# A change to a kernel

A Trainium2 kernel in Tile. Each change is traced through the code before it is run; then its result is given, and at the end why.

## The inputs

From the reference program:

~~~python
D_MODEL = 1024
BATCH = 1
SEQ = 1024
DEPTH = 1
FOX_HEAD_DIM = 64
FOX_HEADS = (D_MODEL // 2) // FOX_HEAD_DIM
FOX_WIDTH = FOX_HEADS * FOX_HEAD_DIM
RET_HEAD_DIM = 128
RET_HEADS = (D_MODEL - FOX_WIDTH) // RET_HEAD_DIM
RET_WIDTH = RET_HEADS * RET_HEAD_DIM
MIX_WIDTH = FOX_WIDTH + RET_WIDTH
D_FF = 256 * int(math.ceil(8 * D_MODEL / 3 / 256))
CONV_WIDTH = 3
Q_BLOCK = 128
RET_CHUNK = 128
ROPE_BASE = 10000.0
LN_EPS = 1e-5
GN_EPS = 1e-6
ALPHA = (2 * DEPTH) ** 0.25
BETA = (8 * DEPTH) ** -0.25
IN_SIZES = [FOX_WIDTH, FOX_WIDTH, FOX_WIDTH, FOX_HEADS,
            RET_WIDTH, RET_WIDTH, RET_WIDTH, RET_WIDTH]
IN_COLS = sum(IN_SIZES)
IN_SPLITS = [int(v) for v in np.cumsum(IN_SIZES)[:-1]]
kernel_name = "fox_retnet_hymba_deepnorm_adaln_layer"
_drawn_inputs = setup_inputs
def setup_inputs(seed: int = 0) -> dict:
    key = jax.random.key(seed)
    ks = jax.random.split(key, 16)
    f32 = jnp.float32
    x = jax.random.normal(ks[0], (BATCH, SEQ, D_MODEL), f32)
    c = jax.random.normal(ks[1], (BATCH, D_MODEL), f32)
    w_ada = jax.random.normal(ks[2], (DEPTH, D_MODEL, 6 * D_MODEL), f32) * D_MODEL ** -0.5
    b_ada = 0.01 * jax.random.normal(ks[3], (DEPTH, 6 * D_MODEL), f32)
    col_scale = np.ones((IN_COLS,), np.float32)
    fv0 = 2 * FOX_WIDTH
    col_scale[fv0:fv0 + FOX_WIDTH] = BETA
    rv0 = 3 * FOX_WIDTH + FOX_HEADS + 2 * RET_WIDTH
    col_scale[rv0:rv0 + RET_WIDTH] = BETA
    w_in = (jax.random.normal(ks[4], (DEPTH, D_MODEL, IN_COLS), f32)
            * D_MODEL ** -0.5 * jnp.asarray(col_scale))
    b_f = 2.0 + 0.1 * jax.random.normal(ks[5], (DEPTH, FOX_HEADS), f32)
    w_out = jax.random.normal(ks[6], (DEPTH, MIX_WIDTH, D_MODEL), f32) * MIX_WIDTH ** -0.5 * BETA
    ln1_g = 1.0 + 0.02 * jax.random.normal(ks[7], (DEPTH, D_MODEL), f32)
    ln1_b = 0.02 * jax.random.normal(ks[8], (DEPTH, D_MODEL), f32)
    w_up = jax.random.normal(ks[9], (DEPTH, D_MODEL, 2 * D_FF), f32) * D_MODEL ** -0.5 * BETA
    conv_w = jax.random.normal(ks[10], (DEPTH, CONV_WIDTH, 2 * D_FF), f32) * CONV_WIDTH ** -0.5
    conv_b = 0.02 * jax.random.normal(ks[11], (DEPTH, 2 * D_FF), f32)
    w_down = jax.random.normal(ks[12], (DEPTH, D_FF, D_MODEL), f32) * D_FF ** -0.5 * BETA
    ln2_g = 1.0 + 0.02 * jax.random.normal(ks[13], (DEPTH, D_MODEL), f32)
    ln2_b = 0.02 * jax.random.normal(ks[14], (DEPTH, D_MODEL), f32)
    return {"x": x, "c": c, "w_ada": w_ada, "b_ada": b_ada, "w_in": w_in,
            "b_f": b_f, "w_out": w_out, "ln1_g": ln1_g, "ln1_b": ln1_b,
            "w_up": w_up, "conv_w": conv_w, "conv_b": conv_b, "w_down": w_down,
            "ln2_g": ln2_g, "ln2_b": ln2_b}
def setup_inputs(seed=0):
    import zlib
    import numpy as np
    out = dict(_drawn_inputs(seed))
    spreads = {}
    factors = {'b_ada': 8.0,
     'b_f': 64.0,
     'ln1_g': 7.872,
     'ln1_b': 8.283,
     'conv_b': 8.0,
     'ln2_g': 7.517,
     'ln2_b': 7.871}
    for name, (base, spread) in spreads.items():
        noise = np.random.default_rng([zlib.crc32(name.encode()), seed]).standard_normal(out[name].shape)
        drawn = base * np.exp(spread * noise) if base else spread * noise
        out[name] = __import__('jax').numpy.asarray(drawn.astype(out[name].dtype))
    for name, factor in factors.items():
        out[name] = (out[name] * factor).astype(out[name].dtype)
    return out
~~~

## The kernel

This version passes the check below. Parts that the changes do not touch are left out, as marked.

~~~python
from contextlib import ExitStack
import concourse.bass as bass
import concourse.tile as tile
from concourse import mybir
from concourse.masks import make_identity
from concourse._compat import with_exitstack
F32 = mybir.dt.float32
F32R = mybir.dt.float32r
BF16 = mybir.dt.bfloat16
I32 = mybir.dt.int32
AF = mybir.ActivationFunctionType
ALU = mybir.AluOpType
P = 128
S = 1024
D = 1024
NT = S // P
ND = D // P
FH = 8
RH = 4
DFF = 2816
NFF = DFF // P
ALPHA = 2.0 ** 0.25
LN_EPS = 1e-5
GN_EPS = 1e-6
BIG = 1e30
# ... lines 26 to 50 left out
):
    nc = tc.nc
    PS = bass.MemoryType.PSUM
    cp = ctx.enter_context(tc.tile_pool(name="cp", bufs=1))
    sp = ctx.enter_context(tc.tile_pool(name="sp", bufs=1))
    dp = ctx.enter_context(tc.tile_pool(name="dp", bufs=1, space=bass.MemoryType.DRAM))
    NB = {"H": 16, "VM": 10, "R": 3, "X": 16, "S": 2, "T": 4}
    def slot(tag, shape, dtype, name):
        return sp.tile(shape, dtype, tag=tag, bufs=NB[tag], name=name)
    def tmp(shape, dtype, name):
        return sp.tile(shape, dtype, tag="T", bufs=4, name=name)
    def small(shape, name):
        return sp.tile(shape, F32, tag="s", bufs=24, name=name)
    def f(ap):
        return ap.bitcast(F32)
    ident = cp.tile([P, P], F32, tag="ident", name="ident")
    make_identity(nc, ident)
    identb = cp.tile([P, P], BF16, tag="identb", name="identb")
    nc.vector.tensor_copy(identb, ident)
    epsc = cp.tile([P, 1], F32, tag="epsc", name="epsc")
    nc.vector.memset(epsc, LN_EPS)
    ones = cp.tile([P, P], F32, tag="ones", name="ones")
    nc.vector.memset(ones, 1.0)
    maskb = cp.tile([P, P], BF16, tag="maskb", name="maskb")
# ... lines 75 to 79 left out
    tri = cp.tile([P, P], F32, tag="tri", name="tri")
# ... lines 81 to 85 left out
    cs = cp.tile([P, ND], F32, tag="cs", name="cs")
    nc.sync.dma_start(cs, cT)
    bcol = cp.tile([P, 4, ND], F32, tag="bcol", name="bcol")
    nc.sync.dma_start(bcol, b_cols)
    cse = small([P, ND], "cse")
    nc.scalar.activation(cse, cs, AF.Exp, scale=-1.0)
# ... lines 92 to 98 left out
    mod2 = cp.tile([P, 2, ND], F32, tag="mod2", name="mod2")
    g_row = cp.tile([P, D], F32, tag="g_row", name="g_row")
    def rsqrt(y, t, n, name):
        nc.vector.tensor_scalar(
            out=y.bitcast(I32), in0=t.bitcast(I32), scalar1=-0.5,
            scalar2=float(0x5F3759DF), op0=ALU.mult, op1=ALU.add,
        )
        w = small([P, n], f"w{name}")
        for _ in range(3):
            if n == 1:
                nc.vector.scalar_tensor_tensor(
                    out=w, in0=y, scalar=t, in1=y, op0=ALU.mult, op1=ALU.mult
                )
            else:
                nc.vector.tensor_tensor(out=w, in0=y, in1=y, op=ALU.mult)
                nc.vector.tensor_tensor(out=w, in0=w, in1=t, op=ALU.mult)
            nc.vector.tensor_scalar(
                out=w, in0=w, scalar1=-0.5, scalar2=1.5, op0=ALU.mult, op1=ALU.add
            )
            nc.vector.tensor_tensor(out=y, in0=y, in1=w, op=ALU.mult)
    ps = ctx.enter_context(tc.tile_pool(name="ps", bufs=1, space=PS))
    def bank2(name):
        return ps.tile([P, 1024], F32, tag="A", bufs=2, name=name)
    def bank(name):
        return ps.tile([P, 512], F32, tag="B", bufs=4, name=name)
    def bcast_rows(src, n):
        return bass.AP(tensor=src.tensor, offset=src.offset, ap=[[0, P], [1, n]])
    gates = dp.tile([2, D], F32, tag="gates", name="gates")
    def mod_part(m, k, st):
        if k == 0:
            st["acc"] = slot("VM", [P, D], F32, f"macc{m}")
        acc = st["acc"]
        a = st["a"]
        if k == 0:
            nc.vector.tensor_scalar(
                out=acc, in0=a, scalar1=cs[:, 0:1], scalar2=None, op0=ALU.mult
            )
        else:
            nc.vector.scalar_tensor_tensor(
                out=acc, in0=a, scalar=cs[:, k:k + 1], in1=acc,
                op0=ALU.mult, op1=ALU.add,
            )
    def mod_end(m, acc):
        if m < 2:
# ... lines 143 to 148 left out
            nc.vector.tensor_tensor(
                out=mod2[:, m, :], in0=pt[:, :ND], in1=bcol[:, 2 + m, :], op=ALU.add
            )
            return
        row = slot("R", [1, D], F32, f"grow{m}")
        nc.sync.dma_start(row, b_rows[m - 2:m - 1, :])
        for n in range(2):
            sl = slice(n * 512, (n + 1) * 512)
            pt = bank(f"mr{m}_{n}")
            nc.tensor.matmul(pt[0:1, :], ones[:, 0:1], acc[:, sl], start=True, stop=True)
            nc.vector.tensor_tensor(
                out=row[:, sl], in0=row[:, sl], in1=pt[0:1, :], op=ALU.add
            )
        nc.sync.dma_start(gates[m - 2:m - 1, :], row)
    hhi, hlo = [], []
    def ret_w(h, j, raw):
        tag = "X" if h % 2 == 0 else "VM"
        w = slot(tag, [P, 2, 512], F32R, f"wr{h}_{j}")
        nc.scalar.copy(w[:, 0, :], raw)
        eng = nc.vector if h == 1 else nc.gpsimd
        eng.tensor_tensor(out=w[:, 1, :], in0=raw, in1=f(w[:, 0, :]), op=ALU.subtract)
        return w
    def three(pt, ahi, alo, whi, wlo, start, stop):
        nc.tensor.matmul(pt, ahi, whi, start=start, stop=False)
        nc.tensor.matmul(pt, ahi, wlo, start=False, stop=False)
        nc.tensor.matmul(pt, alo, whi, start=False, stop=stop)
    blk = tc.block(name='r', schedule_with_timeline_sim=True)
    blk.__enter__()
    fa = [bank2(f"fa{i}") for i in range(2)]
    first = [fa[0][:, :512], fa[0][:, 512:], fa[1][:, :512], fa[1][:, 512:]]
    first += [bank(f"fb{i}") for i in range(3)]
    m1 = bank("m1")
    w0 = []
    mod1 = cp.tile([P, ND, 2], F32, tag="mod1", name="mod1")
    DIRECT = {0: 2, 1: 2}
    def h_slice(j):
        a = [slot("VM", [P, 4, 256], F32, f"ada1_{j}_{k}") for k in range(2)]
        for k in range(2):
            nc.sync.dma_start(a[k], ada1[j, :, 4 * k:4 * k + 4, :])
        xt = slot("X", [P, S], F32, f"xt{j}")
        nc.sync.dma_start(xt, xT[j * P:(j + 1) * P, :])
        raw = slot("R", [P, 512], F32, f"wrr0_{j}")
        nc.sync.dma_start(raw, w_ret[0, :, j, :])
        w0.append(ret_w(0, j, raw))
        acc = tmp([P, 256], F32, f"acc1_{j}")
        for k in range(ND - DIRECT.get(j, 0)):
            src = a[k // 4][:, k % 4, :]
            if k == 0:
                nc.vector.tensor_scalar(
                    out=acc, in0=src, scalar1=cs[:, 0:1], scalar2=None, op0=ALU.mult
                )
            else:
                nc.vector.scalar_tensor_tensor(
                    out=acc, in0=src, scalar=cs[:, k:k + 1], in1=acc,
                    op0=ALU.mult, op1=ALU.add,
                )
        return a, acc, xt
    def h_mod(j, a, acc, xt):
        pt = m1[:, 2 * j:2 * j + 2]
        for i in range(2):
# ... lines 209 to 223 left out
        sc, sh = mod1[:, j, 0:1], mod1[:, j, 1:2]
        nc.scalar.activation(hi, xt, AF.Identity, scale=sc, bias=sh)
        nc.scalar.activation(xt, xt, AF.Identity, scale=sc, bias=sh)
        nc.gpsimd.tensor_tensor(out=lo, in0=xt, in1=f(hi), op=ALU.subtract)
        hhi.append(hi)
        hlo.append(lo)
    hs = [h_slice(0), h_slice(1), h_slice(2)]
    h_mod(0, *hs[0])
    h_mod(1, *hs[1])
    for j in range(ND):
        if j + 3 < ND:
            hs.append(h_slice(j + 3))
        hi, lo = hhi[j], hlo[j]
        for c in range(7):
            if c == 3 and j + 2 < ND:
                h_mod(j + 2, *hs[j + 2])
            t = hi[:, c * P:(c + 1) * P]
            nc.tensor.matmul(first[c], t, w0[j][:, 0, :], start=(j == 0), stop=False)
            nc.tensor.matmul(first[c], t, w0[j][:, 1, :], start=False, stop=False)
        for c in range(7):
            nc.tensor.matmul(first[c], lo[:, c * P:(c + 1) * P], w0[j][:, 0, :],
                             start=False, stop=(j == ND - 1))
    tr = slot("S", [P, 2, NT, 64], F32, "trig")
    nc.sync.dma_start(tr, trig)
    dec = slot("S", [P, RH, P], F32, "dec")
    nc.sync.dma_start(dec, decay)
    rc = cp.tile([P, 3, RH], F32, tag="rc", name="rc")
    nc.sync.dma_start(rc, rcols)
    mixR = dp.tile([RH, P, S], F32, tag="mixR", name="mixR")
    def ret_load(h, j, ws):
        raw = slot("R", [P, 2, 512], F32, f"wrr{h}_{j}")
        nc.sync.dma_start(raw, w_ret[h, :, j:j + 2, :])
        ws.append(ret_w(h, j, raw[:, 0, :]))
        ws.append(ret_w(h, j + 1, raw[:, 1, :]))
    def ret_proj(h, c, ws, part, pt):
        if part == 0:
            pt = bank2(f"rp{h}_{c}")[:, :512]
        for j in range(4 * part, 4 * part + 4):
            three(pt, hhi[j][:, c * P:(c + 1) * P], hlo[j][:, c * P:(c + 1) * P],
                  ws[j][:, 0, :], ws[j][:, 1, :], j == 0, j == ND - 1)
        return pt
    def ret_evac(h, c, pt, st):
        row = st["st"][c // 2][:, c % 2, :]
        nc.scalar.copy(row, pt)
        qk = row[:, 0:256].rearrange("p (a b d) -> p a b d", a=2, b=2)
        cos = tr[:, 0, c, :]
        sb = tr[:, 1, c, :].unsqueeze(1).to_broadcast([P, 2, 64])
        t2 = tmp([P, 2, 2, 64], F32, f"rt{h}_{c}")
        nc.gpsimd.tensor_tensor(out=t2[:, :, 0, :], in0=qk[:, :, 1, :], in1=sb, op=ALU.mult)
        nc.gpsimd.tensor_tensor(out=t2[:, :, 1, :], in0=qk[:, :, 0, :], in1=sb, op=ALU.mult)
        nc.vector.tensor_tensor(
            out=qk, in0=qk, in1=cos.unsqueeze(1).unsqueeze(1).to_broadcast([P, 2, 2, 64]),
            op=ALU.mult,
        )
        nc.vector.tensor_tensor(
            out=qk[:, :, 0, :], in0=qk[:, :, 0, :], in1=t2[:, :, 0, :], op=ALU.subtract
        )
        nc.vector.tensor_tensor(
            out=qk[:, :, 1, :], in0=qk[:, :, 1, :], in1=t2[:, :, 1, :], op=ALU.add
        )
    def ret_a(h, c, st):
        row = st["st"][c // 2][:, c % 2, :]
        pq = bank(f"pq{h}_{c}")
        nc.tensor.transpose(pq[:, 0:128], row[:, 0:P], ident)
        nc.tensor.transpose(pq[:, 128:256], row[:, P:2 * P], ident)
        qkT = tmp([P, 256], F32, f"qkT{h}_{c}")
        nc.scalar.copy(qkT, pq[:, 0:256])
        st["qkT", c] = qkT
        if c < NT - 1:
            kz = sp.tile([P, P], F32, tag="kz", bufs=1, name=f"kz{h}_{c}")
            nc.vector.tensor_scalar(
                out=kz, in0=row[:, P:2 * P], scalar1=rc[:, 0, h:h + 1], scalar2=None,
                op0=ALU.mult,
            )
            st["kz"] = kz
    def ret_b(h, c, st):
        row = st["st"][c // 2][:, c % 2, :]
        qkT, v = st["qkT", c], row[:, 2 * P:3 * P]
        pS = bank(f"pS{h}_{c}")
        nc.tensor.matmul(pS[:, 0:128], qkT[:, 128:256], qkT[:, 0:128], start=True, stop=True)
        if c < NT - 1:
            nc.tensor.matmul(pS[:, 128:256], st["kz"], v, start=True, stop=True)
        sT = sp.tile([P, P], F32, tag="sT", bufs=1, name=f"sT{h}_{c}")
        nc.vector.tensor_tensor(out=sT, in0=pS[:, 0:128], in1=dec[:, h, :], op=ALU.mult)
        st["sT"] = sT
        if c < NT - 1:
            R = sp.tile([P, P], F32, tag="Rs", bufs=2, name=f"R{h}_{c}")
            if c == 0:
                nc.vector.tensor_copy(R, pS[:, 128:256])
            else:
                nc.vector.scalar_tensor_tensor(
                    out=R, in0=st["R"][-1], scalar=rc[:, 1, h:h + 1], in1=pS[:, 128:256],
                    op0=ALU.mult, op1=ALU.add,
                )
            st["R"].append(R)
    def ret_c(h, c, st):
        row = st["st"][c // 2][:, c % 2, :]
        q, k, v, g = (row[:, i * P:(i + 1) * P] for i in range(4))
        po = bank(f"po{h}_{c}")
        nc.tensor.matmul(po[:, 0:128], st["sT"], v, start=True, stop=(c == 0))
        if c > 0:
            nc.tensor.matmul(
                po[:, 0:128], st["qkT", c][:, 0:128], st["R"][c - 1], start=False, stop=True
            )
        bs = small([P, 6], f"bs{h}_{c}")
        nc.vector.bn_stats(out=bs, in_=po[:, 0:128])
        nc.scalar.copy(q, po[:, 0:128])
        nc.vector.bn_aggr(out=st["mv"][:, c, :], in_=bs)
        nc.scalar.activation(k, g, AF.Exp, scale=-1.0)
        nc.vector.tensor_scalar(out=k, in0=k, scalar1=1.0, scalar2=None, op0=ALU.add)
        nc.vector.reciprocal(k, k)
        nc.vector.tensor_tensor(out=g, in0=g, in1=k, op=ALU.mult)
    def ret_norm(h, st):
        t = small([P, NT], f"gt{h}")
        nc.vector.tensor_scalar(
            out=t, in0=st["mv"][:, :, 1], scalar1=rc[:, 2, h:h + 1], scalar2=None,
            op0=ALU.mult,
        )
        nc.vector.tensor_scalar(
            out=t, in0=t, scalar1=rc[:, 2, h:h + 1], scalar2=GN_EPS,
            op0=ALU.mult, op1=ALU.add,
        )
        r = small([P, NT], f"gr{h}")
        rsqrt(r, t, NT, f"g{h}")
        nc.vector.tensor_scalar(
            out=r, in0=r, scalar1=rc[:, 2, h:h + 1], scalar2=None, op0=ALU.mult
        )
        st["r"] = r
    def ret_gate(h, c, st):
        row = st["st"][c // 2][:, c % 2, :]
        o, g = row[:, 0:P], row[:, 3 * P:4 * P]
        nc.vector.tensor_scalar(
            out=o, in0=o, scalar1=st["mv"][:, c, 0:1], scalar2=st["r"][:, c:c + 1],
            op0=ALU.subtract, op1=ALU.mult,
        )
        nc.gpsimd.tensor_tensor(out=o, in0=o, in1=g, op=ALU.mult)
    def ret_out(h, half, st):
        pt = bank(f"py{h}_{half}")
        for i in range(4):
            c = half * 4 + i
            nc.tensor.transpose(
                pt[:, i * P:(i + 1) * P], st["st"][c // 2][:, c % 2, 0:P], ident
            )
        for q in range(2):
            yt = tmp([P, 256], F32, f"yt{h}_{half}_{q}")
            nc.scalar.copy(yt, pt[:, q * 256:(q + 1) * 256])
            s0 = half * 512 + q * 256
            nc.sync.dma_start(mixR[h, :, s0:s0 + 256], yt)
    wv = []
    def v_load(j):
        raw = slot("R", [P, 2, 520], F32, f"wvr{j}")
        nc.sync.dma_start(raw, w_v[:, j:j + 2, :])
        for i in range(2):
            w = slot("X", [P, 2, 520], F32R, f"wv{j + i}")
            nc.scalar.copy(w[:, 0, :], raw[:, i, :])
            nc.gpsimd.tensor_tensor(
                out=w[:, 1, :], in0=raw[:, i, :], in1=f(w[:, 0, :]), op=ALU.subtract
            )
            wv.append(w)
    sts = []
    def ret_state(h):
        sts.append({
            "st": [slot("X", [P, 2, 512], F32, f"rst{h}_{i}") for i in range(4)],
            "mv": sp.tile([P, NT, 2], F32, tag="mv", bufs=2, name=f"mv{h}"),
            "R": [],
        })
    mst = {}
    items = []
    OUT = {4: 0, 6: 1}
    for n in range(RH * NT):
        items.append((n, ret_a, n))
        if n > 0:
            items.append((n, ret_c, n - 1))
            c = n % NT
            if n >= NT:
                if c == 0:
                    items.append((n, ret_norm, n - 1))
                pair = range(2 * c - 2, 2 * c) if 1 <= c <= 4 else ()
                items += [(n, ret_gate, n - c - NT + k) for k in pair]
                if c in OUT:
                    items.append((n, ret_out, n - c - NT + OUT[c]))
        items.append((n, ret_b, n))
    last = RH * NT - 1
    head3 = last + 1 - NT
    items += [(last, ret_c, last), (last + 2, ret_norm, last)]
    items += [(last + 3 + k // 2, ret_gate, head3 + k) for k in range(NT)]
    items += [(last + 8, ret_out, head3), (last + 10, ret_out, head3 + 1)]
    def emit(m, count):
        if items and m - items[0][0] >= 2:
            count += 2
        while count > 0 and items and items[0][0] <= m:
            _, fn, n = items.pop(0)
            h, c = divmod(n, NT)
            if fn is ret_norm:
                fn(h, sts[h])
            elif fn in (ret_gate, ret_out):
                fn(h, c, sts[h])
            else:
                fn(h, c, sts[h])
                count -= 1
    def mod_load(n):
        m, k = divmod(n, ND)
        if m < 4:
            mst["next"] = slot("R", [P, D], F32, f"ada2_{m}_{k}")
            nc.sync.dma_start(mst["next"], ada2[m, k])
    def mod_piece(n):
        m, k = divmod(n, ND)
        if m < 4:
            mst["a"] = mst["next"]
            mod_load(n + 1)
            mod_part(m, k, mst)
            if k == ND - 1:
                mod_end(m, mst["acc"])
    ret_state(0)
    for c in range(7):
        ret_evac(0, c, first[c], sts[0])
    ws, nws = w0, []
    for j in range(0, ND, 2):
        ret_load(1, j, nws)
    mod_load(0)
    for m in range(NT - 1, RH * NT):
        h, c = divmod(m, NT)
        if c == 0:
            ret_state(h)
            ws, nws = nws, []
        pt = ret_proj(h, c, ws, 0, None)
        emit(m - 1, 2)
        ret_proj(h, c, ws, 1, pt)
        ret_evac(h, c, pt, sts[h])
        emit(m - 1, 1)
        if m >= NT:
            mod_piece(m - NT)
        if h > 0 and 3 <= c < 7:
            if h < RH - 1:
                ret_load(h + 1, 2 * (c - 3), nws)
            else:
                v_load(2 * (c - 3))
    blk.__exit__(None, None, None)
    def fox_w(h):
        raw = slot("R", [P, ND, P], F32, f"wqkr{h}")
        nc.sync.dma_start(raw, w_qk[h])
        whi = slot("X", [P, ND, P], F32R, f"wqh{h}")
        wlo = slot("X", [P, ND, P], F32R, f"wql{h}")
        nc.scalar.copy(whi, raw)
        for q in range(2):
            sl = slice(4 * q, 4 * q + 4)
            nc.vector.tensor_tensor(
                out=wlo[:, sl, :], in0=raw[:, sl, :], in1=f(whi[:, sl, :]), op=ALU.subtract
            )
        return whi, wlo
    bfb = cp.tile([P, FH], F32, tag="bfb", name="bfb")
    nc.sync.dma_start(bfb, bcast_rows(b_f, FH))
    L = cp.tile([P, NT, FH], F32, tag="L", name="L")
    V2 = [slot("VM", [P, NT, P], F32R, f"V2_{h}") for h in range(FH)]
    cum_d = dp.tile([64, P], F32, tag="cum_d", name="cum_d")
    def v_proj(c, n):
        n0, n1 = (0, 256) if n == 0 else (256, 520)
        pt = bank2(f"vp{c}_{n}") if c % 2 else bank(f"vp{c}_{n}")
        for j in range(ND):
            three(pt[:, :n1 - n0], hhi[j][:, c * P:(c + 1) * P],
                  hlo[j][:, c * P:(c + 1) * P],
                  wv[j][:, 0, n0:n1], wv[j][:, 1, n0:n1], j == 0, j == ND - 1)
        if n == 1:
            nc.vector.tensor_tensor(
                out=L[:, c, :], in0=pt[:, 256:264], in1=bfb, op=ALU.add
            )
        for i in range(4):
            h = 4 * n + i
            a, b = (0, 64) if h % 2 == 0 else (64, 0)
            nc.scalar.copy(V2[h][:, c, a:a + 64], pt[:, i * 64:(i + 1) * 64])
            nc.vector.tensor_tensor(
                out=V2[h][:, c, b:b + 64], in0=pt[:, i * 64:(i + 1) * 64],
                in1=f(V2[h][:, c, a:a + 64]), op=ALU.subtract,
            )
    def lt(name):
        return sp.tile([P, NT, FH], F32, tag="lt", bufs=4, name=name)
    def log_forget():
        e = lt("le")
        nc.scalar.activation(e, L, AF.Abs)
        nc.scalar.activation(e, e, AF.Exp, scale=-1.0)
        z = lt("lz")
        nc.vector.tensor_scalar(out=z, in0=e, scalar1=2.0, scalar2=None, op0=ALU.add)
        nc.vector.reciprocal(z, z)
        nc.vector.tensor_tensor(out=z, in0=z, in1=e, op=ALU.mult)
        z2 = lt("lz2")
        nc.vector.tensor_tensor(out=z2, in0=z, in1=z, op=ALU.mult)
        nc.vector.tensor_scalar(
            out=e, in0=z2, scalar1=1.0 / 17.0, scalar2=1.0 / 15.0, op0=ALU.mult, op1=ALU.add
        )
        for k in (13, 11, 9, 7, 5, 3, 1):
            nc.vector.tensor_tensor(out=e, in0=e, in1=z2, op=ALU.mult)
            nc.vector.tensor_scalar(
                out=e, in0=e, scalar1=1.0 / k, scalar2=None, op0=ALU.add
            )
        nc.vector.scalar_tensor_tensor(
            out=e, in0=e, scalar=2.0, in1=z, op0=ALU.mult, op1=ALU.mult
        )
        nc.vector.tensor_scalar(out=L, in0=L, scalar1=0.0, scalar2=None, op0=ALU.min)
        nc.vector.tensor_tensor(out=L, in0=L, in1=e, op=ALU.subtract)
        Lp = lt("lp")
        nc.vector.memset(Lp[:, 0, :], 0.0)
        for c in range(1, NT):
            nc.vector.tensor_tensor(
                out=Lp[:, c, :], in0=Lp[:, c - 1, :], in1=L[:, c - 1, :], op=ALU.add
            )
        return Lp
    def cum_forget(Lp):
        pc = bank("pcum")
        nc.tensor.matmul(pc[:, :64], tri, L.rearrange("p c h -> p (c h)"),
                         start=True, stop=False)
        nc.tensor.matmul(pc[:, :64], ones, Lp.rearrange("p c h -> p (c h)"),
                         start=False, stop=True)
        cum = lt("cum")
        cumr = cum.rearrange("p c h -> p (c h)").rearrange("p (h c) -> p h c", h=FH)
        nc.vector.tensor_copy(cumr, pc[:, :64].rearrange("p (c h) -> p h c", h=FH))
        return cum
    def cum_store(cum):
        pc = bank("pcumT")
        nc.tensor.transpose(pc[:64, :P], cum.rearrange("p c h -> p (c h)"), ident)
        cumT = tmp([64, P], F32, "cumT")
        nc.vector.tensor_copy(cumT, pc[:64, :P])
        nc.sync.dma_start(cum_d, cumT)
    for q in range(2 * NT):
        n, c = 1 - q // NT, q % NT
        v_proj(c, n)
        emit(RH * NT + q, 2)
        if q % 2 == 0:
            mod_piece(RH * NT - NT + q // 2)
        if q == 3:
            w = fox_w(0)
        if q == 9:
            Lp = log_forget()
        if q == 11:
            cum = cum_forget(Lp)
            nw = fox_w(1)
        if q == 12:
            cum_store(cum)
    mixF = {}
    def fox_alloc(h):
        t = {n: slot("X", [P, S], F32R, f"{n}{h}") for n in ("qh", "ql", "ks")}
        t["nb"] = slot("X" if h < 2 else "VM", [P, S], F32, f"nb{h}")
        nc.sync.dma_start(t["nb"], bass.AP(
            tensor=cum_d.tensor, offset=cum_d.offset + h * S, ap=[[0, P], [1, S]]))
        return t
    def fox_proj(h, w, T, t, part):
        whi, wlo = w
        qh, ql, ks = T["qh"], T["ql"], T["ks"]
        sl = slice(t * 512, (t + 1) * 512)
        if part == 0:
            T["pt"] = bank(f"qk{h}_{t}")
# ... lines 574 to 580 left out
        if part == 3:
            nc.scalar.activation(qh[:64, sl], pt[:64], AF.Copy, scale=-0.125)
            nc.scalar.copy(ks[:64, sl], pt[64:])
            nc.vector.scalar_tensor_tensor(
# ... lines 585 to 592 left out
    def fox_scores(h, i, T):
        qh, ql, ks, nb = T["qh"], T["ql"], T["ks"], T["nb"]
        span = (i + 1) * P
        tag = "S" if i % 2 == 0 else "R" if h < FH - 1 else "VM"
        Ssb = slot(tag, [P, S], F32, f"S{h}_{i}")
        cuts = [(0, min(max(span, 256), 512))]
        if span > 512:
            cuts.append((512, max(span, 768)))
        mn = small([P, 1], f"mn{h}_{i}")
        qs = slice(i * P, (i + 1) * P)
        pt = bank2(f"ps{h}_{i}")
        for k0, k1 in cuts:
            last = k0 <= i * P < k1
            nc.tensor.matmul(pt[:, k0:k1], qh[:, qs], ks[:, k0:k1], start=True, stop=False)
            nc.tensor.matmul(pt[:, k0:k1], ql[:, qs], ks[:, k0:k1],
                             start=False, stop=not last)
            if last:
                nc.tensor.matmul(pt[:, i * P:(i + 1) * P], identb, maskb,
                                 start=False, stop=True)
        nc.vector.tensor_tensor_reduce(
            out=Ssb[:, :span], in0=pt[:, :span], in1=nb[:, :span], scale=1.0, scalar=3e38,
            op0=ALU.add, op1=ALU.min, accum_out=mn,
        )
        den = small([P, 1], f"dn{h}_{i}")
        nc.scalar.activation(
            Ssb[:, :span], Ssb[:, :span], AF.Exp, scale=-1.0, bias=mn, accum_out=den,
        )
        nc.vector.reciprocal(den, den)
        nc.gpsimd.tensor_tensor(
            out=Ssb[:, :span], in0=Ssb[:, :span], in1=den.to_broadcast([P, span]),
# ... lines 623 to 625 left out
    PT = {}
    def fox_turn(h, i, Ssb):
        g, qo = divmod(i, 2)
        nkb = 2 * g + 2
        if qo == 0:
# ... lines 631 to 648 left out
    def fox_pv(h, g):
        odd = h % 2
        nkb = 2 * g + 2
        pts = PT.pop((h, g))
        pv = bank(f"pv{h}_{g}")
        for kb in range(nkb):
            for u in range(2):
                nc.tensor.matmul(
                    pv[:, :256], V2[h][:, kb, :], pts[kb // 4][u][:, kb % 4, :],
                    start=(kb == 0 and u == 0), stop=(kb == nkb - 1 and u == 1),
                )
        a, b = (0, 64) if not odd else (64, 0)
        dst = mixF[h // 4, g // 2][a:a + 64, (h // 2) % 2, (g % 2) * 256:(g % 2) * 256 + 256]
        nc.scalar.copy(dst, pv[b:b + 64, :256])
        nc.vector.tensor_tensor(out=dst, in0=pv[a:a + 64, :256], in1=dst, op=ALU.add)
    lnc = cp.tile([P, 2, ND], F32, tag="lnc", name="lnc")
    nc.sync.dma_start(lnc, ln1_cols)
    AB = cp.tile([P, 2, ND], F32, tag="AB", name="AB")
    nc.vector.tensor_tensor(out=AB, in0=lnc, in1=mod2[:, 0:1, :].to_broadcast([P, 2, ND]),
                            op=ALU.mult)
    nc.vector.tensor_tensor(out=AB[:, 1, :], in0=AB[:, 1, :], in1=mod2[:, 1, :], op=ALU.add)
    def ln_stats(acc, nm):
        bs = small([P, 2, 6], f"lbs{nm}")
        for n in range(2):
            nc.vector.bn_stats(out=bs[:, n, :], in_=acc[:, n * 512:(n + 1) * 512])
        mv = small([P, 2], f"lmv{nm}")
        nc.vector.bn_aggr(out=mv, in_=bs)
        r = small([P, 1], f"lr{nm}")
        nc.scalar.activation(r, mv[:, 1:2], AF.Sqrt, bias=epsc)
        nc.vector.reciprocal(r, r)
        return mv[:, 0:1], r
    def layer_norm_(acc, nm):
        mu, r = ln_stats(acc, nm)
        nb_ = small([P, 1], f"lnb{nm}")
        nc.vector.scalar_tensor_tensor(
            out=nb_, in0=mu, scalar=-1.0, in1=r, op0=ALU.mult, op1=ALU.mult
        )
        nc.scalar.activation(acc, acc, AF.Identity, scale=r, bias=nb_)
    accs = []
    h2 = {}
    lrow = {}
    def residual(i):
        if i % 4 == 0:
            for k in range(2):
                lrow[k] = slot("X" if i == 0 else "H", [P, D], F32, f"lrow{k}_{i}")
                nc.sync.dma_start(lrow[k], bcast_rows(ln_rows[k], D))
                nc.scalar.activation(lrow[k], lrow[k], AF.Copy, scale=ALPHA)
        nc.gpsimd.tensor_tensor(out=accs[i], in0=accs[i], in1=lrow[0], op=ALU.mult)
        nc.gpsimd.tensor_tensor(out=accs[i], in0=accs[i], in1=lrow[1], op=ALU.add)
    def h2_tiles(i):
        half, q0 = i // 4, (i % 4) * P
# ... lines 700 to 704 left out
        for q in range(2):
# ... lines 706 to 709 left out
            for jp in range(2 * q, 2 * q + 2):
                t_ = tmp([P, 2, P], F32, f"hf{i}_{jp}")
                for b in range(2):
                    j = 2 * jp + b
                    nc.scalar.activation(
                        t_[:, b, :], pt[:, (j % 4) * P:(j % 4 + 1) * P], AF.Identity,
                        scale=AB[:, 0, j:j + 1], bias=AB[:, 1, j:j + 1],
                    )
                dh = h2[jp, half, 0][:, :, q0:q0 + P]
# ... lines 719 to 723 left out
    def wo_load(m):
        wraw[m] = slot("X", [P, D], F32, f"wor{m}")
        nc.sync.dma_start(wraw[m], w_out[m * P:(m + 1) * P, :])
    def wo_split(m):
        raw = wraw[m]
        hi = slot("H", [P, D], F32R, f"woh{m}")
        lo = slot("H", [P, D], F32R, f"wol{m}")
        nc.scalar.copy(hi, raw)
        eng = nc.gpsimd if m in (1, 2, 3, 5) else nc.vector
        eng.tensor_tensor(out=lo, in0=raw, in1=f(hi), op=ALU.subtract)
        wo[m] = (hi, lo)
    sos, mxs, ops = {}, {}, {}
    def x_load(i):
        acc = slot("VM", [P, D], F32, f"acc{i}")
        nc.sync.dma_start(acc, x[i * P:(i + 1) * P, :])
        accs.append(acc)
    def op_load(i):
        so = slot("X" if i < 2 else "S", [P, S], F32, f"so{i}")
        sos[i] = so
        nc.sync.dma_start(
            so[:, 0:512].rearrange("p (h s) -> p h s", h=RH),
            mixR[:, :, i * P:(i + 1) * P].rearrange("h d s -> d h s"),
        )
# ... lines 747 to 760 left out
    def op_mm(i, m4):
        if m4 == 1:
            ops[i] = bank2(f"op{i}")
        s_ = mxs[i, m4]
        for n in range(2):
            sl = slice(n * 512, (n + 1) * 512)
            for m in range(4 * m4, 4 * m4 + 4):
                three(ops[i][:, sl], s_[:, 0, m % 4, :], s_[:, 1, m % 4, :],
                      wo[m][0][:, sl], wo[m][1][:, sl], m == 4, m == 3)
    def op_end(i):
        acc, t_ = accs[i], sos[i][:, 512:1024]
        for n in range(2):
            sl = slice(n * 512, (n + 1) * 512)
            nc.vector.tensor_tensor(out=t_, in0=ops[i][:, sl], in1=g_row[:, sl], op=ALU.mult)
            nc.vector.scalar_tensor_tensor(
                out=acc[:, sl], in0=acc[:, sl], scalar=ALPHA, in1=t_,
                op0=ALU.mult, op1=ALU.add,
            )
        layer_norm_(acc, f"a{i}")
    LAG = 3
    LOADS = {1: (4,), 2: (5, 6), 3: (7,), 4: (0,), 5: (1,), 6: (2,), 7: (3,)}
    SPLITS = {5: (4,), 6: (5,), 7: (6, 7), 8: (0, 1), 9: (2, 3)}
    T = {0: fox_alloc(0)}
# ... lines 784 to 787 left out
    def proj(h, i):
        if i < 3:
            fox_proj(h, w, T[h], 1, i + 1)
        elif h + 1 < FH:
            fox_proj(h + 1, w, T[h + 1], *divmod(i - 3, 4))
    for s_ in range(FH * NT + LAG + 1):
        h, i = divmod(s_, NT)
        if h < FH:
            if i == 0:
                if h % 4 == 0:
                    for half in range(2):
                        mixF[h // 4, half] = slot("VM", [P, 2, 512], F32, f"mixF{h // 4}_{half}")
            if i == 3:
                w = nw
                if h + 1 < FH:
                    T[h + 1] = fox_alloc(h + 1)
            if i >= 3:
                proj(h, i)
            Sb[s_] = fox_scores(h, i, T[h])
            if i == 4 and h + 2 < FH:
                nw = fox_w(h + 2)
        r = s_ - LAG - 1
        if r >= 0 and r % 2 == 1:
            fox_pv(r // NT, (r % NT) // 2)
        r = s_ - LAG
        if 0 <= r < FH * NT:
            fox_turn(r // NT, r % NT, Sb.pop(r))
        if h < FH and not (i >= 3):
            proj(h, i)
        if h == FH - 1 and i == 0:
            for q in range(2):
                op_load(q)
                op_split(q, 1)
            nc.sync.dma_start(g_row, bcast_rows(gates[0], D))
        if h == FH - 1:
            for m in LOADS.get(i, ()):
                wo_load(m)
            for m in SPLITS.get(i, ()):
                wo_split(m)
        if s_ == FH * NT:
            for m in SPLITS[8]:
                wo_split(m)
            for q in range(2):
                x_load(q)
            op_mm(0, 1)
        if s_ == FH * NT + 1:
            op_mm(1, 1)
            for m in SPLITS[9]:
# ... lines 836 to 848 left out
        if i > 0:
            h2_tiles(i - 1)
            if i - 1 < 4:
                residual(i - 1)
    def up_w(m, tag="R"):
        raw = slot(tag, [P, ND, P], F32, f"wur{m}")
        nc.sync.dma_start(raw, w_up[m])
        hi = slot("H", [P, ND, P], F32R, f"wuh{m}")
        lo = slot("H", [P, ND, P], F32R, f"wul{m}")
        nc.scalar.copy(hi, raw)
        nc.vector.tensor_tensor(out=lo, in0=raw, in1=f(hi), op=ALU.subtract)
        return hi, lo
    cw = cp.tile([P, 2 * NFF, 4], F32, tag="cw", name="cw")
    nc.sync.dma_start(cw, conv)
    def up_half(m, w, pt, t):
        whi, wlo = w
        o = pt[:, t * 512:(t + 1) * 512]
        for j in range(ND):
            hh = h2[j // 2, t, 0][:, j % 2, :]
            hl = h2[j // 2, t, 1][:, j % 2, :]
            nc.tensor.matmul(o, whi[:, j, :], hh, start=(j == 0), stop=False)
            nc.tensor.matmul(o, whi[:, j, :], hl, start=False, stop=False)
            nc.tensor.matmul(o, wlo[:, j, :], hh, start=False, stop=(j == ND - 1))
    def conv3(m, pt):
        y = slot("VM" if m < NFF else "S", [P, S], F32, f"y{m}")
        nc.scalar.activation(y, pt, AF.Identity, scale=cw[:, m, 2:3], bias=cw[:, m, 3:4])
        nc.vector.scalar_tensor_tensor(
            out=y[:, 1:], in0=pt[:, :S - 1], scalar=cw[:, m, 1:2], in1=y[:, 1:],
            op0=ALU.mult, op1=ALU.add,
        )
        nc.vector.scalar_tensor_tensor(
            out=y[:, 2:], in0=pt[:, :S - 2], scalar=cw[:, m, 0:1], in1=y[:, 2:],
            op0=ALU.mult, op1=ALU.add,
        )
        return y
    def up(ff):
        ys = []
        for u in range(2):
            m = u * NFF + ff
            pt = bank2(f"up{m}")
            for t in range(2):
                up_half(m, uw[ff][u], pt, t)
            ys.append(conv3(m, pt))
        return ys
    def geglu(ff, ya, yb):
        nc.scalar.activation(ya, ya, AF.Gelu)
        nc.vector.tensor_tensor(out=ya, in0=ya, in1=yb, op=ALU.mult)
        gh = slot("H", [P, S], F32R, f"gh{ff}")
        gl = slot("H", [P, S], F32R, f"gl{ff}")
        nc.scalar.copy(gh, ya)
        nc.vector.tensor_tensor(out=gl, in0=ya, in1=f(gh), op=ALU.subtract)
        gs[ff] = (gh, gl)
    def down_w(ff):
        tag = "X" if ff >= NFF - 3 else "H"
        raw = slot("R", [P, D], F32, f"wdr{ff}")
        nc.sync.dma_start(raw, w_down[ff * P:(ff + 1) * P, :])
        nc.gpsimd.tensor_tensor(out=raw, in0=raw, in1=g_row, op=ALU.mult)
        hi = slot(tag, [P, D], F32R, f"wdh{ff}")
        lo = slot(tag, [P, D], F32R, f"wdl{ff}")
        nc.scalar.copy(hi, raw)
        nc.vector.tensor_tensor(out=lo, in0=raw, in1=f(hi), op=ALU.subtract)
        wd[ff] = (hi, lo)
    def down_tile(i, ffs, sums=None):
        for n in range(2):
            sl = slice(n * 512, (n + 1) * 512)
            pt = bank(f"dn{i}_{n}_{ffs[0]}")
            for q, ff in enumerate(ffs):
                gh, gl = gs[ff]
                three(pt, gh[:, i * P:(i + 1) * P], gl[:, i * P:(i + 1) * P],
                      wd[ff][0][:, sl], wd[ff][1][:, sl], q == 0, q == len(ffs) - 1)
            if sums is None:
                nc.vector.tensor_tensor(
                    out=accs[i][:, sl], in0=accs[i][:, sl], in1=pt, op=ALU.add
                )
            else:
                nc.vector.tensor_tensor_reduce(
                    out=accs[i][:, sl], in0=accs[i][:, sl], in1=pt, scale=1.0,
                    scalar=(0.0 if n == 0 else sums[:, 0:1]), op0=ALU.add, op1=ALU.add,
                    accum_out=sums[:, n:n + 1],
                )
    def finish1(i):
        nmu = small([P, 1], f"fm{i}")
        nc.vector.tensor_scalar(
            out=nmu, in0=fin[i][:, 1:2], scalar1=-1.0 / D, scalar2=None, op0=ALU.mult
        )
        sq = slot("S", [P, D], F32, f"fsq{i}")
        ss = small([P, 1], f"fs{i}")
        nc.scalar.activation(sq, accs[i], AF.Square, bias=nmu, accum_out=ss)
        nc.scalar.activation(ss, ss, AF.Sqrt, scale=1.0 / D, bias=epsc)
# ... lines 938 to 965 left out
    def up_w2(ff):
        if ff < NFF:
            uw[ff] = (up_w(ff), up_w(NFF + ff))
# ... lines 969 to 973 left out
    def up_step(ff):
        ys = up(ff)
        up_w2(ff + 1)
        geglu(ff, *ys)
# ... lines 978 to 1020 left out
    rc = np.stack([zeta, gch, xi], axis=1)
    return trig.astype(f32), dec.astype(f32), rc.astype(f32)
def kernel(**inputs):
# ... lines 1024 to 1032 left out
    trig, dec, rc = _tables()
# ... lines 1034 to 1060 left out
    for name, v in arrs.items():
        v = np.ascontiguousarray(v)
        arrays[f"in_{name}_dram"] = v
        args.append(nc.dram_tensor(f"in_{name}_dram", v.shape, mybir.dt.from_np(v.dtype), kind="ExternalInput").ap())
    args.append(nc.dram_tensor("out_0_dram", (S, D), F32, kind="ExternalOutput").ap())
# ... lines 1066 to 1070 left out
~~~

## The check

Each version is built for the chip and then run in the instruction-level simulator with its race detector on. The run must end, and the outputs must be finite and agree with the reference within bounds. A version can fail by a data race, a semaphore race, a deadlock, NaN or inf, wrong values, a read of memory that it has not written, or a refusal by the build. The simulator fills memory that was never written with NaN and refuses most reads of bytes that still belong to an earlier tile. Tile gives a tile its slot at its first write; tiles of one tag take their slots in the order in which the code first writes them, while other ready work may be reordered; a deadlock over slots is found when the kernel is built.

## Change 1, to the kernel above

~~~diff
--- before.py
+++ after.py
@@ -185,7 +185,7 @@
         a = [slot("VM", [P, 4, 256], F32, f"ada1_{j}_{k}") for k in range(2)]
         for k in range(2):
             nc.sync.dma_start(a[k], ada1[j, :, 4 * k:4 * k + 4, :])
-        xt = slot("X", [P, S], F32, f"xt{j}")
+        xt = slot("VM" if j < 6 else "S", [P, S], F32, f"xt{j}")
         nc.sync.dma_start(xt, xT[j * P:(j + 1) * P, :])
         raw = slot("R", [P, 512], F32, f"wrr0_{j}")
         nc.sync.dma_start(raw, w_ret[0, :, j, :])
@@ -249,6 +249,12 @@
     nc.sync.dma_start(dec, decay)
     rc = cp.tile([P, 3, RH], F32, tag="rc", name="rc")
     nc.sync.dma_start(rc, rcols)
+    bfb = cp.tile([P, FH], F32, tag="bfb", name="bfb")
+    nc.sync.dma_start(bfb, bcast_rows(b_f, FH))
+    lnc = cp.tile([P, 2, ND], F32, tag="lnc", name="lnc")
+    nc.sync.dma_start(lnc, ln1_cols)
+    cw = cp.tile([P, 2 * NFF, 4], F32, tag="cw", name="cw")
+    nc.sync.dma_start(cw, conv)
     mixR = dp.tile([RH, P, S], F32, tag="mixR", name="mixR")
     def ret_load(h, j, ws):
         raw = slot("R", [P, 2, 512], F32, f"wrr{h}_{j}")
@@ -268,7 +274,7 @@
         qk = row[:, 0:256].rearrange("p (a b d) -> p a b d", a=2, b=2)
         cos = tr[:, 0, c, :]
         sb = tr[:, 1, c, :].unsqueeze(1).to_broadcast([P, 2, 64])
-        t2 = tmp([P, 2, 2, 64], F32, f"rt{h}_{c}")
+        t2 = slot("R", [P, 2, 2, 64], F32, f"rt{h}_{c}")
         nc.gpsimd.tensor_tensor(out=t2[:, :, 0, :], in0=qk[:, :, 1, :], in1=sb, op=ALU.mult)
         nc.gpsimd.tensor_tensor(out=t2[:, :, 1, :], in0=qk[:, :, 0, :], in1=sb, op=ALU.mult)
         nc.vector.tensor_tensor(
@@ -290,7 +296,7 @@
         nc.scalar.copy(qkT, pq[:, 0:256])
         st["qkT", c] = qkT
         if c < NT - 1:
-            kz = sp.tile([P, P], F32, tag="kz", bufs=1, name=f"kz{h}_{c}")
+            kz = sp.tile([P, P], F32, tag="kz", bufs=2, name=f"kz{h}_{c}")
             nc.vector.tensor_scalar(
                 out=kz, in0=row[:, P:2 * P], scalar1=rc[:, 0, h:h + 1], scalar2=None,
                 op0=ALU.mult,
@@ -303,11 +309,11 @@
         nc.tensor.matmul(pS[:, 0:128], qkT[:, 128:256], qkT[:, 0:128], start=True, stop=True)
         if c < NT - 1:
             nc.tensor.matmul(pS[:, 128:256], st["kz"], v, start=True, stop=True)
-        sT = sp.tile([P, P], F32, tag="sT", bufs=1, name=f"sT{h}_{c}")
+        sT = sp.tile([P, P], F32, tag="sT", bufs=2, name=f"sT{h}_{c}")
         nc.vector.tensor_tensor(out=sT, in0=pS[:, 0:128], in1=dec[:, h, :], op=ALU.mult)
         st["sT"] = sT
         if c < NT - 1:
-            R = sp.tile([P, P], F32, tag="Rs", bufs=2, name=f"R{h}_{c}")
+            R = sp.tile([P, P], F32, tag="Rs", bufs=3, name=f"R{h}_{c}")
             if c == 0:
                 nc.vector.tensor_copy(R, pS[:, 128:256])
             else:
@@ -318,7 +324,7 @@
             st["R"].append(R)
     def ret_c(h, c, st):
         row = st["st"][c // 2][:, c % 2, :]
-        q, k, v, g = (row[:, i * P:(i + 1) * P] for i in range(4))
+        q, v = row[:, 0:P], row[:, 2 * P:3 * P]
         po = bank(f"po{h}_{c}")
         nc.tensor.matmul(po[:, 0:128], st["sT"], v, start=True, stop=(c == 0))
         if c > 0:
@@ -329,10 +335,13 @@
         nc.vector.bn_stats(out=bs, in_=po[:, 0:128])
         nc.scalar.copy(q, po[:, 0:128])
         nc.vector.bn_aggr(out=st["mv"][:, c, :], in_=bs)
-        nc.scalar.activation(k, g, AF.Exp, scale=-1.0)
-        nc.vector.tensor_scalar(out=k, in0=k, scalar1=1.0, scalar2=None, op0=ALU.add)
-        nc.vector.reciprocal(k, k)
-        nc.vector.tensor_tensor(out=g, in0=g, in1=k, op=ALU.mult)
+    def ret_swish(h, c, st):
+        row = st["st"][c // 2][:, c % 2, :]
+        k, g = row[:, P:2 * P], row[:, 3 * P:4 * P]
+        nc.scalar.activation(k, g, AF.Tanh, scale=0.5)
+        nc.vector.scalar_tensor_tensor(
+            out=g, in0=k, scalar=1.0, in1=g, op0=ALU.add, op1=ALU.mult
+        )
     def ret_norm(h, st):
         t = small([P, NT], f"gt{h}")
         nc.vector.tensor_scalar(
@@ -346,7 +355,7 @@
         r = small([P, NT], f"gr{h}")
         rsqrt(r, t, NT, f"g{h}")
         nc.vector.tensor_scalar(
-            out=r, in0=r, scalar1=rc[:, 2, h:h + 1], scalar2=None, op0=ALU.mult
+            out=r, in0=r, scalar1=rc[:, 2, h:h + 1], scalar2=0.5, op0=ALU.mult, op1=ALU.mult
         )
         st["r"] = r
     def ret_gate(h, c, st):
@@ -388,39 +397,35 @@
             "R": [],
         })
     mst = {}
-    items = []
-    OUT = {4: 0, 6: 1}
+    A0, N0, O0, O1 = 3, 5, 5, 9
+    todo, ends = {}, {}
+    def at(t, fn, h, c):
+        todo.setdefault(t, []).append((fn, h, c))
     for n in range(RH * NT):
-        items.append((n, ret_a, n))
-        if n > 0:
-            items.append((n, ret_c, n - 1))
-            c = n % NT
-            if n >= NT:
-                if c == 0:
-                    items.append((n, ret_norm, n - 1))
-                pair = range(2 * c - 2, 2 * c) if 1 <= c <= 4 else ()
-                items += [(n, ret_gate, n - c - NT + k) for k in pair]
-                if c in OUT:
-                    items.append((n, ret_out, n - c - NT + OUT[c]))
-        items.append((n, ret_b, n))
-    last = RH * NT - 1
-    head3 = last + 1 - NT
-    items += [(last, ret_c, last), (last + 2, ret_norm, last)]
-    items += [(last + 3 + k // 2, ret_gate, head3 + k) for k in range(NT)]
-    items += [(last + 8, ret_out, head3), (last + 10, ret_out, head3 + 1)]
-    def emit(m, count):
-        if items and m - items[0][0] >= 2:
-            count += 2
-        while count > 0 and items and items[0][0] <= m:
-            _, fn, n = items.pop(0)
-            h, c = divmod(n, NT)
-            if fn is ret_norm:
+        h, c = divmod(n, NT)
+        ta = max(2 * n + A0, 2 * NT - 2 + n)
+        late = ta == 2 * n + A0
+        tb = ta + 1
+        t_c = tb + (2 if late else 1)
+        at(t_c, ret_c, h, c)
+        ends[h] = t_c
+        at(tb, ret_b, h, c)
+        at(ta, ret_a, h, c)
+        at(t_c + 1, ret_swish, h, c)
+    for h in range(RH):
+        t = max(2 * NT * (h + 1) + N0, ends[h] + 1)
+        at(t, ret_norm, h, None)
+        for c in range(NT):
+            at(t + 1 + c, ret_gate, h, c)
+        at(t + O0, ret_out, h, 0)
+        at(t + O1, ret_out, h, 1)
+    RANK = (ret_c, ret_b, ret_a, ret_swish, ret_norm, ret_gate, ret_out)
+    def emit(t):
+        for fn, h, c in sorted(todo.pop(t, []), key=lambda e: RANK.index(e[0])):
+            if c is None:
                 fn(h, sts[h])
-            elif fn in (ret_gate, ret_out):
-                fn(h, c, sts[h])
             else:
                 fn(h, c, sts[h])
-                count -= 1
     def mod_load(n):
         m, k = divmod(n, ND)
         if m < 4:
@@ -447,10 +452,10 @@
             ret_state(h)
             ws, nws = nws, []
         pt = ret_proj(h, c, ws, 0, None)
-        emit(m - 1, 2)
+        emit(2 * m)
         ret_proj(h, c, ws, 1, pt)
         ret_evac(h, c, pt, sts[h])
-        emit(m - 1, 1)
+        emit(2 * m + 1)
         if m >= NT:
             mod_piece(m - NT)
         if h > 0 and 3 <= c < 7:
@@ -458,7 +463,6 @@
                 ret_load(h + 1, 2 * (c - 3), nws)
             else:
                 v_load(2 * (c - 3))
-    blk.__exit__(None, None, None)
     def fox_w(h):
         raw = slot("R", [P, ND, P], F32, f"wqkr{h}")
         nc.sync.dma_start(raw, w_qk[h])
@@ -471,8 +475,6 @@
                 out=wlo[:, sl, :], in0=raw[:, sl, :], in1=f(whi[:, sl, :]), op=ALU.subtract
             )
         return whi, wlo
-    bfb = cp.tile([P, FH], F32, tag="bfb", name="bfb")
-    nc.sync.dma_start(bfb, bcast_rows(b_f, FH))
     L = cp.tile([P, NT, FH], F32, tag="L", name="L")
     V2 = [slot("VM", [P, NT, P], F32R, f"V2_{h}") for h in range(FH)]
     cum_d = dp.tile([64, P], F32, tag="cum_d", name="cum_d")
@@ -546,18 +548,19 @@
     for q in range(2 * NT):
         n, c = 1 - q // NT, q % NT
         v_proj(c, n)
-        emit(RH * NT + q, 2)
+        emit(2 * RH * NT + q)
         if q % 2 == 0:
             mod_piece(RH * NT - NT + q // 2)
         if q == 3:
             w = fox_w(0)
-        if q == 9:
+        if q == 8:
             Lp = log_forget()
-        if q == 11:
+        if q == 12:
             cum = cum_forget(Lp)
             nw = fox_w(1)
-        if q == 12:
+        if q == 14:
             cum_store(cum)
+    blk.__exit__(None, None, None)
     mixF = {}
     def fox_alloc(h):
         t = {n: slot("X", [P, S], F32R, f"{n}{h}") for n in ("qh", "ql", "ks")}
@@ -661,8 +664,6 @@
         dst = mixF[h // 4, g // 2][a:a + 64, (h // 2) % 2, (g % 2) * 256:(g % 2) * 256 + 256]
         nc.scalar.copy(dst, pv[b:b + 64, :256])
         nc.vector.tensor_tensor(out=dst, in0=pv[a:a + 64, :256], in1=dst, op=ALU.add)
-    lnc = cp.tile([P, 2, ND], F32, tag="lnc", name="lnc")
-    nc.sync.dma_start(lnc, ln1_cols)
     AB = cp.tile([P, 2, ND], F32, tag="AB", name="AB")
     nc.vector.tensor_tensor(out=AB, in0=lnc, in1=mod2[:, 0:1, :].to_broadcast([P, 2, ND]),
                             op=ALU.mult)
@@ -858,8 +859,6 @@
         nc.scalar.copy(hi, raw)
         nc.vector.tensor_tensor(out=lo, in0=raw, in1=f(hi), op=ALU.subtract)
         return hi, lo
-    cw = cp.tile([P, 2 * NFF, 4], F32, tag="cw", name="cw")
-    nc.sync.dma_start(cw, conv)
     def up_half(m, w, pt, t):
         whi, wlo = w
         o = pt[:, t * 512:(t + 1) * 512]
~~~

### Trace

1. The hunks, in order.
- `xt` moves from tag X to VM (j<6) or S (j=6,7).
- The `bfb`, `lnc`, `cw` loads move up into block r.
- `t2` moves from tag T (4 slots) to R (3 slots).
- `kz`, `sT` go to 2 bufs, `Rs` to 3.
- The swish leaves `ret_c` for `ret_swish`, as Tanh.
- `ret_norm` gains a factor 0.5.
- `items` is replaced by the timed table `todo`; `emit(t)` pops one time.
- The main loop calls `emit(2*m)`, `emit(2*m+1)`; the v loop calls `emit(64+q)`.
- `log_forget`, `cum_forget`, `cum_store` move to q=8, 12, 14.
- `blk.__exit__` moves behind the v loop.

2. Is every table entry emitted? Times emitted are 14..63, then 64..79. `ta = max(2n+3, 14+n)`: n=0 gives 14, n=10 gives 24 (early), n=11 gives 25 on both sides (late), n=31 gives 65, tb=66, t_c=68, swish 69. Norm: h=0 max(21, 23+1)=24; h=1 max(37,37)=37; h=2 53; h=3 69. The last gate is at 77, the last `ret_out` at 78. All lie within 14..79.

3. Is each chunk evacuated before `ret_a`? Chunks 0..6 are evacuated before the loop; from n=7 on, chunk n is evacuated in trip m=n, before `emit(2m+1)`. n=7: ta=21, evac before 15. n=10: 24 against 21. Late: 2n+3 against 2n+1. `sts[h]` exists from m=8h, before ta. Every `ret_a` reads a written row.

4. Do the single-entry keys `st["kz"]`, `st["sT"]` get overwritten too soon? Early: time T runs `ret_c(n-2)`, `ret_b(n-1)`, `ret_a(n)` in RANK order, so sT(n-2) is read before it is replaced and kz(n-1) before `ret_a(n)`. Late: a at 2n+3, b at 2n+4, c at 2n+6, where b(n+1) follows c(n) by RANK. Changeover: c(10) at 26, b(11) at 26, c first. `R[c-1]` is read by c(n) one or two times after R[c] is written; with R[c+1] written after that read, three slots suffice.

5. `ret_swish` overwrites k: its readers are the transpose and `kz` in `ret_a`, earlier in code. The value is g·(tanh(g/2)+1) = 2·g·sigmoid(g), and `scalar2=0.5` in `ret_norm` halves it, applied once in `ret_gate`. Tanh shares `exp_and_others` with Exp per the Trainium skill, "ScalarE: Activation LUTs". Order: swish(7) at 24 precedes norm(0) at 24 by RANK, gates 25..32; swish(15) at 37, gate of c=7 at 45. `ret_out` half 0 at t+5 needs gates 0..3 (t+1..t+4); half 1 at t+9 follows gate 7 at t+8. `mv` (2 bufs): mv0 is last read at 32, mv2 first written by c(16) at 38. The dataflow holds.

6. Tag VM, prologue (10 slots). Write order: a0,a0,xt0,a1,a1,xt1,a2,a2,xt2 (9), then `h_mod(0)`, `h_mod(1)` free slice 0 and 1, then slice 3. At most slices j+2 and j+3 plus one are live, 9 tiles. Slice 3 needs only `h_mod(0)`, written earlier in code. The body of `h_mod` that reads `a` is left out. No cycle shows here.

7. Tag S (2 slots): xt6, xt7, then `tr`, `dec`. xt6 is freed by `h_mod(6)` (trip j=4), xt7 by `h_mod(7)` (j=5), both before `tr` in code and independent of it. `tr` and `dec` merely wait.

8. Tag R (3 slots) with `t2`. Before the loop: seven t2, four `wrr1`, then `ada2_0_0` from `mod_load(0)`, held until m=8. Each t2 is written and consumed inside `ret_evac`, needing only its row and `tr`. In trip m: t2(m), then `mod_piece` writes next ada while the current one is read just after, then a raw. Peak: current, next, and one transient, 3. `wrr` raws feed `ret_w`, whose `w` needs an X or VM slot, so a stall there blocks R; those tags follow.

9. Tag VM, main loop. wr1: 8 tiles until m=15, macc0 from m=8 (9), macc1 from m=16. wr3 loads at m=19..22 after wr1 is dead: 8 + macc1, freed at m=23; macc2 at m=24. In the v loop wr3 is dead; V2_4..7 from q=0, macc3 from q=0 to q=14, V2_0..3 at q=8: 9 of 10.

10. Tag X (16), main loop. w0 (8) until m=7, rst0 (4), rst1 from m=8,10,12,14. wr2 is written at the ends of m=11,12,13,14, two each. rst0_0,1 are freed at time 29 (m=14, second emit), rst0_2,3 at 33 (m=16). End of m=13: 4+3+6=13. Evac(14) adds rst1_3: 14; time 29 frees two: 12; wr2 adds two: 14. m=16: rst2_0 gives 15, time 33 gives 13. m=18: 14; m=20: 15; time 42 (m=21) frees two; m=22: 14; time 46 frees two; wr2 dies at m=23. The peak stays below 16.

11. Tag X, head 3 and v loop. rst2 (4), rst3 at m=24,26,28,30, wv two each at m=27..30. Out(2,0) at 58 (m=29), out(2,1) at 62. End m=28: 4+3+4=11; m=29: 2+3+6; m=30: 2+4+8=14; m=31: 12. At q=3 `fox_w(0)` adds two: 14. rst3 frees at 74 (q=10) and 78 (q=14). q=12 `fox_w(1)`: 8+2+2+2=14. After the loop wv and rst3 are dead, and `fox_alloc(0)` finds room.

12. Tag T (4): qkT lives from a to c, two times early, three late: early a(n) follows c(n-2), so 2 live; late 2 live. `yt` and `cumT` are transient. Banks B (4): `first[4..6]` and `m1` are freed by evac before time 14; pq, pS, po, py, pcum are consumed in their own function. No holder waits on a later allocation.

13. `log_forget` at q=8: L is written for n=1, q=0..7, all eight chunks, by then. `bfb` is loaded earlier than before. `lt`: e, z, z2, Lp, then `cum` takes a freed slot at q=12. `cum_d` is stored at q=14 and read in `fox_alloc(0)` after it. `mixR` half 1 of head 3 is stored at q=14, read in `op_load` later.

14. Space. Added: kz, sT, Rs 512 B each, 1536 B per partition. Slot sizes are unchanged: xt is 4096 B as VM and S tiles already are; t2 is 1024 B under R's 4160 B. Rough total: H 65536, VM 40960, R 12480, X 66560, S 8192, T 4096 (197824), plus s 24×64, kz/sT/Rs 3584, mv, lt about 1200, cp about 8000 (g_row 4096, ident, ones, tri, cw 704): near 212000 against about 212992. The left-out lines hide exact tile sizes, so the sum cannot be closed; it lies within about 1 KiB of the limit.

15. Weighing. No dataflow, value or slot fault appears in the printed lines. The riskiest access is `ret_c` reading `st["sT"]` in the same time as the next `ret_b`, closed by `RANK = (ret_c, ret_b, ...)`. Remaining risks are the tight SBUF total and slot stalls in the enlarged block under reordering. The forecast is a pass, with a build refusal for space next.

Verdict before the run: it passes the check (chance of passing: 66 in 100).

### Result

The version passed the check.

## Why change 1 passed

A near version produced NaN or inf:

~~~text
NonfiniteError: mixR_523 has 16384 nan elements, 25%
~~~

From that version to this one:

~~~diff
--- before.py
+++ after.py
@@ -275,5 +275,5 @@
         cos = tr[:, 0, c, :]
         sb = tr[:, 1, c, :].unsqueeze(1).to_broadcast([P, 2, 64])
-        t2 = tmp([P, 2, 2, 64], F32, f"rt{h}_{c}")
+        t2 = slot("R", [P, 2, 2, 64], F32, f"rt{h}_{c}")
         nc.gpsimd.tensor_tensor(out=t2[:, :, 0, :], in0=qk[:, :, 1, :], in1=sb, op=ALU.mult)
         nc.gpsimd.tensor_tensor(out=t2[:, :, 1, :], in0=qk[:, :, 0, :], in1=sb, op=ALU.mult)
@@ -339,8 +339,8 @@
         row = st["st"][c // 2][:, c % 2, :]
         k, g = row[:, P:2 * P], row[:, 3 * P:4 * P]
-        nc.scalar.activation(k, g, AF.Exp, scale=-1.0)
-        nc.vector.tensor_scalar(out=k, in0=k, scalar1=1.0, scalar2=None, op0=ALU.add)
-        nc.vector.reciprocal(k, k)
-        nc.vector.tensor_tensor(out=g, in0=g, in1=k, op=ALU.mult)
+        nc.scalar.activation(k, g, AF.Tanh, scale=0.5)
+        nc.vector.scalar_tensor_tensor(
+            out=g, in0=k, scalar=1.0, in1=g, op0=ALU.add, op1=ALU.mult
+        )
     def ret_norm(h, st):
         t = small([P, NT], f"gt{h}")
@@ -356,5 +356,5 @@
         rsqrt(r, t, NT, f"g{h}")
         nc.vector.tensor_scalar(
-            out=r, in0=r, scalar1=rc[:, 2, h:h + 1], scalar2=None, op0=ALU.mult
+            out=r, in0=r, scalar1=rc[:, 2, h:h + 1], scalar2=0.5, op0=ALU.mult, op1=ALU.mult
         )
         st["r"] = r
@@ -398,5 +398,5 @@
         })
     mst = {}
-    A0, N0, O0, O1 = 3, 5, 7, 11
+    A0, N0, O0, O1 = 3, 5, 5, 9
     todo, ends = {}, {}
     def at(t, fn, h, c):
@@ -464,5 +464,4 @@
             else:
                 v_load(2 * (c - 3))
-    blk.__exit__(None, None, None)
     def fox_w(h):
         raw = slot("R", [P, ND, P], F32, f"wqkr{h}")
@@ -555,11 +554,12 @@
         if q == 3:
             w = fox_w(0)
-        if q == 9:
+        if q == 8:
             Lp = log_forget()
-        if q == 11:
+        if q == 12:
             cum = cum_forget(Lp)
             nw = fox_w(1)
-        if q == 12:
+        if q == 14:
             cum_store(cum)
+    blk.__exit__(None, None, None)
     mixF = {}
     def fox_alloc(h):
~~~

The change holds because every entry of `todo` falls on a time that `emit` is called with. The calls cover 14..63 in the main loop (`emit(2 * m)`, `emit(2 * m + 1)`, m=7..31) and 64..79 in the v loop (`emit(2 * RH * NT + q)`, q=0..15). The rule comes from the code: an entry outside those times is never popped, so its instructions are never issued, and no error is raised.

The latest entry is `at(t + O1, ret_out, h, 1)` for head 3, where t = max(64+5, 68+1) = 69. With `A0, N0, O0, O1 = 3, 5, 5, 9` it lands at 78, after the last gate at 77.

The near version has `O1` = 11, so the entry lands at 80, one past the last emit. `ret_out(3, 1)` is dropped and `mixR[3, :, 512:1024]` is never stored; the simulator fills unwritten memory with NaN. `op_load` reads `mixR[:, :, i * P:(i + 1) * P]`, 4×128×128 = 65536 elements; for i=4..7 head 3's share is 128×128 = 16384, or 25%. These are the figures of the message, which names `mixR_523` but not the head; that read is the likely one. On a chip those bytes would be stale DRAM (not run).

The trace in hindsight. The forecast was right. Step 2 decided it: last `ret_out` at 78, inside 14..79; the near version fails exactly there. The times and counts of steps 10 and 11 stand on a recount: the `rst0` pairs are freed at 29 and 33, and tag X peaks at 15 of 16 in the main loop. Step 12 is right that two `qkT` tiles are live, early and late, but false in saying that evac frees `m1`: `ret_evac` reads only `first[c]` there, and `m1` is used in `h_mod`, last at `h_mod(7)`, which still precedes time 14. Steps 4 and 5 hold. Steps 6 and 7 rested on the left-out `h_mod`; step 14's total was a guess. The pass settles the space doubt and the slot-stall doubt for the build.

To carry over. When queued work is moved to a table keyed by time and popped one key at a time, compute the latest and earliest key from the offsets and compare them with the range of keys that the loops actually pop; an entry outside it is dropped silently and leaves its output unwritten.
